# Split input load, deferred constant loads, expert-weight reuse across tiles, and a rebalanced final normalisation

A Trainium2 kernel in raw Bass, reviewed for correctness before it was run.

## The reference

~~~python
import math
import jax, jax.numpy as jnp
from jax import lax
import numpy as np
D_MODEL = 1024
BATCH = 1
SEQ = 512
DEPTH = 1
ATTN_HEADS = 8
ATTN_HEAD_DIM = D_MODEL // 16
ATTN_WIDTH = ATTN_HEADS * ATTN_HEAD_DIM
RET_HEADS = 4
RET_HEAD_DIM = D_MODEL // 8
RET_WIDTH = RET_HEADS * RET_HEAD_DIM
MIX_WIDTH = ATTN_WIDTH + RET_WIDTH
N_IN_SLICES = 7
MOBA_BLOCK = 256
MOBA_TOPK = 3
Q_BLOCK = 128
RET_CHUNK = 256
REL_BUCKETS = 32
REL_MAX_DIST = 128
ROPE_BASE = 10000.0
N_GROUPS = 4
EXPERTS_PER_GROUP = 8
N_EXPERTS = N_GROUPS * EXPERTS_PER_GROUP
D_EXPERT = D_MODEL // 2
TOP_K_INNER = 2
ALPHA = (2.0 * DEPTH) ** 0.25
BETA = (8.0 * DEPTH) ** -0.25
LN_EPS = 1e-5
kernel_name = "hymba_moba_retnet_hmoe_deepnorm"
def layer_norm(x, g, b):
    xf = x.astype(jnp.float32)
    mu = jnp.mean(xf, -1, keepdims=True)
    var = jnp.mean(jnp.square(xf - mu), -1, keepdims=True)
    return ((xf - mu) * lax.rsqrt(var + LN_EPS) * g + b).astype(x.dtype)
def rms_norm(x, g):
    xf = x.astype(jnp.float32)
    return (xf * lax.rsqrt(jnp.mean(jnp.square(xf), -1, keepdims=True) + LN_EPS) * g).astype(x.dtype)
def t5_bucket(dist):
    n = jnp.maximum(dist, 0)
    max_exact = REL_BUCKETS // 2
    nf = jnp.maximum(n, 1).astype(jnp.float32)
    large = max_exact + (jnp.log(nf / max_exact) / math.log(REL_MAX_DIST / max_exact)
                         * (REL_BUCKETS - max_exact)).astype(jnp.int32)
    large = jnp.minimum(large, REL_BUCKETS - 1)
    return jnp.where(n < max_exact, n, large)
def rope(t, pos):
    half = t.shape[-1] // 2
    inv = ROPE_BASE ** (-jnp.arange(half, dtype=jnp.float32) / half)
    ang = pos[:, None].astype(jnp.float32) * inv[None, :]
    cos, sin = jnp.cos(ang), jnp.sin(ang)
    tf = t.astype(jnp.float32)
    t1, t2 = tf[..., :half], tf[..., half:]
    return jnp.concatenate([t1 * cos - t2 * sin, t1 * sin + t2 * cos], -1).astype(t.dtype)
def moba_attention(q, k, v, rel_table):
    B, H, S, Dh = q.shape
    L = MOBA_BLOCK
    nb = S // L
    topk = min(MOBA_TOPK, nb)
    scale = Dh ** -0.5
    k_blk = k.reshape(B, H, nb, L, Dh)
    v_blk = v.reshape(B, H, nb, L, Dh)
    k_mean = jnp.mean(k_blk.astype(jnp.float32), axis=3)
    n_chunks = S // Q_BLOCK
    q_chunks = q.reshape(B, H, n_chunks, Q_BLOCK, Dh).transpose(2, 0, 1, 3, 4)
    table_t = rel_table.astype(jnp.float32).T
    head_idx = jnp.arange(H)[None, :, None, None, None]
    gather = jax.vmap(jax.vmap(lambda kb, idx: kb[idx]))
    def one_chunk(args):
        qc, c = args
        q_pos = c * Q_BLOCK + jnp.arange(Q_BLOCK)
        own = (c * Q_BLOCK) // L
        gate = jnp.einsum('bhqd,bhnd->bhqn', qc.astype(jnp.float32), k_mean)
        gate = jnp.where(jnp.arange(nb) < own, gate, -jnp.inf)
        _, sel = lax.top_k(gate, topk)
        sel_valid = sel < own
        k_sel = gather(k_blk, sel)
        v_sel = gather(v_blk, sel)
        s_sel = jnp.einsum('bhqd,bhqtld->bhqtl', qc, k_sel).astype(jnp.float32) * scale
        k_pos_sel = sel[..., None] * L + jnp.arange(L)
        bucket_sel = t5_bucket(q_pos[None, None, :, None, None] - k_pos_sel)
        s_sel = s_sel + table_t[head_idx, bucket_sel]
        s_sel = jnp.where(sel_valid[..., None], s_sel, -jnp.inf)
        start = own * L
        k_own = lax.dynamic_slice_in_dim(k, start, L, axis=2)
        v_own = lax.dynamic_slice_in_dim(v, start, L, axis=2)
        s_own = jnp.einsum('bhqd,bhld->bhql', qc, k_own).astype(jnp.float32) * scale
        dist_own = q_pos[:, None] - (start + jnp.arange(L))[None, :]
        s_own = s_own + table_t[:, t5_bucket(dist_own)][None]
        s_own = jnp.where(dist_own[None, None] >= 0, s_own, -jnp.inf)
        logits = jnp.concatenate([s_sel.reshape(B, H, Q_BLOCK, topk * L), s_own], -1)
        p = jax.nn.softmax(logits, axis=-1)
        p_sel = p[..., :topk * L].reshape(B, H, Q_BLOCK, topk, L).astype(v.dtype)
        p_own = p[..., topk * L:].astype(v.dtype)
        return (jnp.einsum('bhqtl,bhqtld->bhqd', p_sel, v_sel)
                + jnp.einsum('bhql,bhld->bhqd', p_own, v_own))
    out = lax.map(one_chunk, (q_chunks, jnp.arange(n_chunks)))
    return out.transpose(1, 2, 0, 3, 4).reshape(B, H, S, Dh)
def retention_chunkwise(q, k, v):
    B, H, S, Dk = q.shape
    Dv = v.shape[-1]
    C = RET_CHUNK
    n = S // C
    gammas = 1.0 - jnp.exp(jnp.linspace(math.log(1.0 / 32), math.log(1.0 / 512), H, dtype=jnp.float32))
    log_g = jnp.log(gammas)
    idx = jnp.arange(C, dtype=jnp.float32)
    diff = idx[:, None] - idx[None, :]
    decay_inner = jnp.where(diff[None] >= 0, jnp.exp(jnp.maximum(diff, 0.0)[None] * log_g[:, None, None]), 0.0)
    q_decay = jnp.exp((idx[None, :] + 1.0) * log_g[:, None])[None, :, :, None]
    k_decay = jnp.exp((C - 1.0 - idx[None, :]) * log_g[:, None])[None, :, :, None]
    chunk_decay = jnp.exp(C * log_g)[None, :, None, None]
    def to_chunks(t):
        return t.astype(jnp.float32).reshape(B, H, n, C, t.shape[-1]).transpose(2, 0, 1, 3, 4)
    def step(R, xs):
        qi, ki, vi = xs
        s = jnp.einsum('bhqd,bhkd->bhqk', qi, ki) * decay_inner
        inner = jnp.einsum('bhqk,bhkv->bhqv', s, vi)
        cross = jnp.einsum('bhqd,bhdv->bhqv', qi * q_decay, R)
        R = R * chunk_decay + jnp.einsum('bhkd,bhkv->bhdv', ki * k_decay, vi)
        return R, inner + cross
    R0 = jnp.zeros((B, H, Dk, Dv), jnp.float32)
    _, out = lax.scan(step, R0, (to_chunks(q), to_chunks(k), to_chunks(v)))
    return out.transpose(1, 2, 0, 3, 4).reshape(B, H, S, Dv)
def hybrid_mixer(h, w_in, attn_out_gain, rel_table, w_out):
    B, S, _ = h.shape
    proj = jnp.einsum('bsd,de->bse', h, w_in)
    pad = (-S) % MOBA_BLOCK
    proj = jnp.pad(proj, ((0, 0), (0, pad), (0, 0)))
    Sp = S + pad
    aq, ak, av, rq, rk, rv, rg = jnp.split(proj, N_IN_SLICES, axis=-1)
    def heads(t, nh):
        return t.reshape(B, Sp, nh, -1).transpose(0, 2, 1, 3)
    attn = moba_attention(heads(aq, ATTN_HEADS), heads(ak, ATTN_HEADS), heads(av, ATTN_HEADS), rel_table)
    attn = rms_norm(attn.transpose(0, 2, 1, 3).reshape(B, Sp, ATTN_WIDTH), attn_out_gain)
    pos = jnp.arange(Sp)
    rqh = rope(heads(rq, RET_HEADS), pos)
    rkh = rope(heads(rk, RET_HEADS), pos) * (RET_HEAD_DIM ** -0.5)
    ret = retention_chunkwise(rqh, rkh, heads(rv, RET_HEADS))
    mu = jnp.mean(ret, -1, keepdims=True)
    var = jnp.mean(jnp.square(ret - mu), -1, keepdims=True)
    ret = (ret - mu) * lax.rsqrt(var + LN_EPS)
    ret = ret.transpose(0, 2, 1, 3).reshape(B, Sp, RET_WIDTH)
    ret = (jax.nn.silu(rg.astype(jnp.float32)) * ret).astype(h.dtype)
    cat = jnp.concatenate([attn, ret], -1)[:, :S]
    return jnp.einsum('bse,ed->bsd', cat, w_out)
def hierarchical_moe(x2d, w_rg, b_rg, w_re, b_re, w_gu, w_dn):
    T, D = x2d.shape
    g_prob = jax.nn.softmax((x2d @ w_rg).astype(jnp.float32) + b_rg.astype(jnp.float32), axis=-1)
    g_p, g_idx = lax.top_k(g_prob, 1)
    e_logits = ((x2d @ w_re).astype(jnp.float32) + b_re.astype(jnp.float32)).reshape(T, N_GROUPS, EXPERTS_PER_GROUP)
    e_logits = jnp.take_along_axis(e_logits, jnp.broadcast_to(g_idx[:, :, None], (T, 1, EXPERTS_PER_GROUP)), axis=1)[:, 0]
    e_prob = jax.nn.softmax(e_logits, axis=-1)
    e_p, e_idx = lax.top_k(e_prob, TOP_K_INNER)
    e_p = e_p / jnp.sum(e_p, -1, keepdims=True)
    weights = g_p * e_p
    flat_e = (g_idx * EXPERTS_PER_GROUP + e_idx).reshape(-1)
    order = jnp.argsort(flat_e)
    xs = x2d[order // TOP_K_INNER]
    sizes = jnp.bincount(flat_e, length=N_EXPERTS).astype(jnp.int32)
    gu = lax.ragged_dot(xs, w_gu, sizes)
    hid = jax.nn.silu(gu[:, :D_EXPERT]) * gu[:, D_EXPERT:]
    y = lax.ragged_dot(hid, w_dn, sizes)
    y = jnp.zeros_like(y).at[order].set(y).reshape(T, TOP_K_INNER, D)
    return jnp.sum(y * weights[..., None].astype(y.dtype), axis=1)
def setup_inputs(seed: int = 0) -> dict:
    key = jax.random.key(seed)
    ks = jax.random.split(key, 16)
    f32 = jnp.float32
    x = jax.random.normal(ks[0], (BATCH, SEQ, D_MODEL), f32)
    w_in = jax.random.normal(ks[1], (DEPTH, D_MODEL, N_IN_SLICES * ATTN_WIDTH), f32) * D_MODEL ** -0.5
    col = jnp.arange(N_IN_SLICES * ATTN_WIDTH) // ATTN_WIDTH
    v_cols = (col == 2) | (col == 5)
    w_in = w_in * jnp.where(v_cols, BETA, 1.0).astype(f32)
    attn_out_gain = 1.0 + 0.02 * jax.random.normal(ks[2], (DEPTH, ATTN_WIDTH), f32)
    rel_bias_table = 0.5 * jax.random.normal(ks[3], (REL_BUCKETS, ATTN_HEADS), f32)
    w_out = jax.random.normal(ks[4], (DEPTH, MIX_WIDTH, D_MODEL), f32) * MIX_WIDTH ** -0.5 * BETA
    ln1_g = 1.0 + 0.02 * jax.random.normal(ks[5], (DEPTH, D_MODEL), f32)
    ln1_b = 0.02 * jax.random.normal(ks[6], (DEPTH, D_MODEL), f32)
    w_router_group = jax.random.normal(ks[7], (DEPTH, D_MODEL, N_GROUPS), f32) * D_MODEL ** -0.5
    b_router_group = 0.01 * jax.random.normal(ks[8], (DEPTH, N_GROUPS), f32)
    w_router_expert = jax.random.normal(ks[9], (DEPTH, D_MODEL, N_EXPERTS), f32) * D_MODEL ** -0.5
    b_router_expert = 0.01 * jax.random.normal(ks[10], (DEPTH, N_EXPERTS), f32)
    w_gate_up = jax.random.normal(ks[11], (DEPTH, N_EXPERTS, D_MODEL, 2 * D_EXPERT), f32) * D_MODEL ** -0.5 * BETA
    w_down = jax.random.normal(ks[12], (DEPTH, N_EXPERTS, D_EXPERT, D_MODEL), f32) * D_EXPERT ** -0.5 * BETA
    ln2_g = 1.0 + 0.02 * jax.random.normal(ks[13], (DEPTH, D_MODEL), f32)
    ln2_b = 0.02 * jax.random.normal(ks[14], (DEPTH, D_MODEL), f32)
    return {"x": x, "w_in": w_in, "attn_out_gain": attn_out_gain, "rel_bias_table": rel_bias_table,
            "w_out": w_out, "ln1_g": ln1_g, "ln1_b": ln1_b, "w_router_group": w_router_group,
            "b_router_group": b_router_group, "w_router_expert": w_router_expert,
            "b_router_expert": b_router_expert, "w_gate_up": w_gate_up, "w_down": w_down,
            "ln2_g": ln2_g, "ln2_b": ln2_b}
def reference(x, w_in, attn_out_gain, rel_bias_table, w_out, ln1_g, ln1_b, w_router_group,
              b_router_group, w_router_expert, b_router_expert, w_gate_up, w_down, ln2_g, ln2_b):
    B, S, D = x.shape
    h = x
    for l in range(DEPTH):
        mix = hybrid_mixer(h, w_in[l], attn_out_gain[l], rel_bias_table, w_out[l])
        h = layer_norm(ALPHA * h + mix, ln1_g[l], ln1_b[l])
        ffn = hierarchical_moe(h.reshape(B * S, D), w_router_group[l], b_router_group[l],
                               w_router_expert[l], b_router_expert[l], w_gate_up[l], w_down[l]).reshape(B, S, D)
        h = layer_norm(ALPHA * h + ffn, ln2_g[l], ln2_b[l])
    return h
_drawn_inputs = setup_inputs
def setup_inputs(seed=0):
    import zlib
    import numpy as np
    out = dict(_drawn_inputs(seed))
    spreads = {}
    factors = {'attn_out_gain': 23.628,
     'ln1_b': 2.678,
     'b_router_group': 63.271,
     'b_router_expert': 56.269,
     'ln2_g': 7.446,
     'ln2_b': 7.87}
    for name, (base, spread) in spreads.items():
        noise = np.random.default_rng([zlib.crc32(name.encode()), seed]).standard_normal(out[name].shape)
        drawn = base * np.exp(spread * noise) if base else spread * noise
        out[name] = __import__('jax').numpy.asarray(drawn.astype(out[name].dtype))
    for name, factor in factors.items():
        out[name] = (out[name] * factor).astype(out[name].dtype)
    return out
~~~

## The kernel before

This version passed the check below.

Parts that the change does not touch are left out, as marked.

~~~python
import math
from contextlib import ExitStack
import numpy as np
import concourse.bass as bass
from concourse import mybir
F32 = mybir.dt.float32
F32R = mybir.dt.float32r
U32 = mybir.dt.uint32
I32 = mybir.dt.int32
ALU = mybir.AluOpType
ACT = mybir.ActivationFunctionType
AX = mybir.AxisListType.X
P = 128
SEQ, D = 512, 1024
NT = SEQ // P
KC = D // P
HALF = 512
SLICES = 7
HA, DA = 8, 64
HR, DR = 4, 128
BUCKETS, MAX_DIST = 32, 128
NG, EPG = 4, 8
NE = NG * EPG
DE = 512
ALPHA = 2.0 ** 0.25
EPS = 1e-5
NEG = -1e30
IN_UNITS = SLICES * KC // 2
OUT_UNITS = 2 * KC // 2
FRONT = IN_UNITS + OUT_UNITS
TU = KC + DE // P
RAW = TU
RAW_FRONT = 6
SPLIT = 4
MAXT = 41
PIECE = 32
PIECES = P // PIECE
SKIP = 1 << 20
AQ, AK, AV, RQ, RK, RV, RG = range(SLICES)
STEPS = NT * HA
FIRST = 4 * RQ
ROPE_AT = {(16, 3): 0, (17, 3): 1, (18, 3): 2, (19, 3): 3, (20, 3): 4, (21, 1): 5, (21, 3): 6, (22, 3): 7}
BIAS_AT = 5
RET_FIRST = 4 * (4 * RV + 3) + 1
# ... lines 45 to 53 left out
LINE = 3 * P
def shape_constants():
# ... lines 56 to 58 left out
    ang = np.arange(SEQ, dtype=f)[:, None] * inv[None, :]
    rope = np.stack([np.cos(ang), np.sin(ang)], 1).astype(f)
    gam = f(1) - np.exp(np.linspace(math.log(1 / 32), math.log(1 / 512), HR).astype(f))
    log_g = np.log(gam).astype(f)
# ... lines 63 to 85 left out
    mats[:, -NT:] = r[:, None] + P * np.arange(NT)[None, :]
    return {"c_rope": rope, "c_decay": decay, "c_pick": pick, "c_mats": mats}
def layer_kernel(nc, x, w_in, gain, rel, w_out, ln1_g, ln1_b, w_rg, b_rg, w_re, b_re, w_gu, w_dn,
                 ln2_g, ln2_b, c_rope, c_decay, c_pick, c_mats, out):
    x_d = x[0].rearrange("(i p) d -> i p d", p=P)
    out_d = out[0].rearrange("(i p) d -> i p d", p=P)
    win_d = w_in[0].rearrange("(m c p) (s n) -> s m p c n", c=2, p=P, n=HALF)
    wout_d = w_out[0].rearrange("(m c p) (a n) -> a m p c n", c=2, p=P, n=HALF)
    gu_d = w_gu[0].rearrange("e (c p) n -> e c p n", p=P)
    dn_d = w_dn[0].rearrange("e (c p) n -> e c p n", p=P)
    line_d = nc.dram_tensor("bias_line", (HA, LINE), F32).ap()
    h_d = nc.dram_tensor("h_rows", (SEQ, D), F32).ap()
    y_d = nc.dram_tensor("y_rows", (2 * SEQ, D), F32).ap()
    with ExitStack() as ctx:
        def sb(name, shape, dt=F32):
            return ctx.enter_context(nc.sbuf_tensor(name, shape, dt))
        def sem(name):
            return ctx.enter_context(nc.semaphore(name))
        bank = [ctx.enter_context(nc.psum_tensor(f"bank{i}", [P, HALF], F32)) for i in range(8)]
        h_sb = sb("h_sb", [P, NT, D])
        raw = sb("raw", [P, RAW, D])
        w_hi = sb("w_hi", [P, SPLIT, D], F32R)
        w_lo = sb("w_lo", [P, SPLIT, D], F32R)
# ... lines 109 to 117 left out
        qT = sb("qT", [P, 2, HA // 2, SEQ])
        v_sb = sb("v_sb", [P, NT, HALF])
        rT = sb("rT", [P, 2, HR, SEQ])
        rv_sb = sb("rv_sb", [P, NT, HALF])
        cat = sb("cat", [P, NT, D])
        work = sb("work", [P, 4, HALF])
        gain_b = sb("gain_b", [P, HALF])
        small = sb("small", [P, 128])
        rope = gain_b[:, :].rearrange("p (i a n) -> p i a n", i=NT, a=2)
        bias_t = raw[:, 6:8, :].rearrange("p a (b n) -> p (a b) n", n=2 * P)
        decay_t = raw[:, 8:10, :].rearrange("p a (b n) -> p (a b) n", n=SEQ)
        pick = raw[0:BUCKETS + 1, 10, 0:LINE + P]
        tab = raw[0:BUCKETS + 1, 10, 512:512 + HA]
        line_s = raw[0:HA, 11, 512:512 + LINE]
        turned_t = raw[:, 10:12, :].rearrange("p a (b n) -> p (a b) n", n=2 * P)
        far = small[:, 0:HA]
        hT = qT[:, :, :, :].rearrange("p a b n -> p (a b) n")
        ln1 = rT[:, 1, :, :].rearrange("p (a b) n -> p a (b n)", a=2)
        ln2 = rT[:, 0, :, :].rearrange("p (a b) n -> p a (b n)", a=2)
        xg = v_sb[:, 0:2, :].rearrange("p a n -> p (a n)")
        y_sb = v_sb[:, 2:4, :].rearrange("p a n -> p (a n)")
# ... lines 139 to 142 left out
        NL = NG + NE
# ... lines 144 to 167 left out
            "p (q t) -> p q t", q=PIECES)
        piece_from = room[0:PIECE, 29 * NT * NE:29 * NT * NE + PIECES * MAXT].bitcast(U32).rearrange(
            "p (q t) -> p q t", q=PIECES)
        row_hot = hT[:, 0:2, :].rearrange("p a (n r) -> p (a n) r", r=P)
        tile_hot = hT[:, 2:4, :].rearrange("p a n -> p (a n)")[:, 0:2 * NT * MAXT].rearrange(
            "p (n t) -> p n t", t=MAXT)
        tile_val = hT[:, 4:6, :].rearrange("p a n -> p (a n)")[:, 0:4 * NT * MAXT].rearrange(
            "p (n w t) -> p n w t", w=2, t=MAXT)
        stats = sb("stats", [P, NT, 2, 6])
        mv = sb("mv", [P, NT, 2])
        tlist = sb("tlist", [1, MAXT + 2], I32)
        rows_of = sb("rows_of", [1, MAXT], I32)
        g_idx = sb("g_idx", [PIECE, PIECES], U32)
        s_idx = sb("s_idx", [PIECE, PIECES], U32)
        s_weight = sb("s_weight", [P, 1])
        x_in, mats_in, pick_in, rope_in, decay_in, bias_in, gain_in, router_in, ln1_in, ln2_in = [
            sem(n) for n in ("x_in", "mats_in", "pick_in", "rope_in", "decay_in", "bias_in",
                             "gain_in", "router_in", "ln1_in", "ln2_in")]
        raw_in = [sem(f"raw_in{i}") for i in range(RAW)]
        hi_done, lo_done, split_used = sem("hi_done"), sem("lo_done"), sem("split_used")
        xT_ps, act_hi_ok, act_lo_ok = sem("xT_ps"), sem("act_hi_ok"), sem("act_lo_ok")
        proj_done, proj_out = sem("proj_done"), sem("proj_out")
        roped, rope_ps, rT_ok = sem("roped"), sem("rope_ps"), sem("rT_ok")
        line_ps, line_ok, line_out, far_ok = sem("line_ps"), sem("line_ok"), sem("line_out"), sem("far_ok")
        rs_ps, rs_ok, ro_ps, ro_ok, r_sqrt = (sem(n) for n in ("rs_ps", "rs_ok", "ro_ps", "ro_ok", "r_sqrt"))
        r_var = sem("r_var")
        sc_ps, max_ok, exp_ok, pT_ps, pT_ok, o_ps, o_ok = (
            sem(n) for n in ("sc_ps", "max_ok", "exp_ok", "pT_ps", "pT_ok", "o_ps", "o_ok"))
        rms_var, rms_sqrt, cat_ok, catT_ps = (sem(n) for n in ("rms_var", "rms_sqrt", "cat_ok", "catT_ps"))
        gated, ln_var, ln_sqrt, h_ok, h_out, hT_ps, hT_ok = (
            sem(n) for n in ("gated", "ln_var", "ln_sqrt", "h_ok", "h_out", "hT_ps", "hT_ok"))
        rl_ps, rl_ok, r_exp, m_ok, count_ps, rank_ps, nt_ok, tb_ps, le_ok, hot_ok, list_ps = (
            sem(n) for n in ("rl_ps", "rl_ok", "r_exp", "m_ok", "count_ps", "rank_ps", "nt_ok", "tb_ps", "le_ok",
                             "hot_ok", "list_ps"))
        el_ps, tlist_ok, lists_ok = sem("el_ps"), sem("tlist_ok"), sem("lists_ok")
        g_idx_ok, xg_in, xg_ps, xg_hi, xg_ok = (sem(n) for n in ("g_idx_ok", "xg_in", "xg_ps", "xg_hi", "xg_ok"))
        gu_ps, sig_ok, hid_ok, hidT_ps, hidT_hi_ok, hidT_ok = (
            sem(n) for n in ("gu_ps", "sig_ok", "hid_ok", "hidT_ps", "hidT_hi_ok", "hidT_ok"))
        y_ps, y_ok, ent_cur, y_out = sem("y_ps"), sem("y_ok"), sem("ent_cur"), sem("y_out")
        xg_zero, g_idx_first = sem("xg_zero"), sem("g_idx_first")
        s_idx_ok = sem("s_idx_ok")
        y_in = [sem(f"y_in{i}") for i in range(NT)]
        f_sum, f_var, f_sqrt, f_norm, f_gain, f_ok, f_added, out_sem = (
            sem(n) for n in ("f_sum", "f_var", "f_sqrt", "f_norm", "f_gain", "f_ok", "f_added", "out_sem"))
        dve_seq = sem("dve_seq")
        valid_ok, valid_ps, rows_ok = sem("valid_ok"), sem("valid_ps"), sem("rows_ok")
        bias_ps, bias_ok = sem("bias_ps"), sem("bias_ok")
        block = ctx.enter_context(nc.Block())
        def catT_bank(c):
            return bank[6] if c < 4 else bank[c]
        def raw_slot(u):
            return u % RAW_FRONT
        def unit_view(ring, slot, u):
            return ring[:, slot, :].rearrange("p (c n) -> p c n", c=2)
        @block.sync
        def _(sp):
            for i in range(NT):
                sp.dma_start(h_sb[:, i, :], x_d[i]).then_inc(x_in, 16)
            for u in range(FRONT):
                if u >= RAW_FRONT:
                    sp.wait_ge(lo_done, u - RAW_FRONT + 1)
                s = raw_slot(u)
                src = win_d[u // 4, u % 4] if u < IN_UNITS else wout_d[(u - IN_UNITS) // 4, u % 4]
                sp.dma_start(unit_view(raw, s, u), src).then_inc(raw_in[s], 16)
            sp.wait_ge(ro_ok, HR)
            sp.dma_start(wr[:, :, 0:NG], w_rg[0].rearrange("(c p) n -> p c n", p=P)).then_inc(router_in, 16)
            sp.dma_start(wr[:, :, NG:NL], w_re[0].rearrange("(c p) n -> p c n", p=P)).then_inc(router_in, 16)
            sp.dma_start(br[:, 0:NG], b_rg[0].partition_broadcast(P)).then_inc(router_in, 16)
            sp.dma_start(br[:, NG:NL], b_re[0].partition_broadcast(P)).then_inc(router_in, 16)
            for to, g, b, done in ((ln1, ln1_g, ln1_b, ln1_in), (ln2, ln2_g, ln2_b, ln2_in)):
                sp.dma_start(to[:, 0, :], g[0].partition_broadcast(P)).then_inc(done, 16)
                sp.dma_start(to[:, 1, :], b[0].partition_broadcast(P)).then_inc(done, 16)
            for c in range(TU):
                if c < RAW_FRONT:
                    sp.wait_ge(lo_done, FRONT - RAW_FRONT + c + 1)
                elif c == RAW_FRONT:
                    sp.wait_ge(rs_ok, NT * HR)
                src = gu_d[0, c] if c < KC else dn_d[0, c - KC]
                sp.dma_start(raw[:, c, :], src).then_inc(raw_in[c], 16)
            sp.wait_ge(tlist_ok, 1)
            n_tiles = sp.value_load(tlist[0:1, MAXT:MAXT + 1], min_val=2, max_val=MAXT - 2)
            with sp.Fori(1, n_tiles) as t:
                e = sp.value_load(tlist[0:1, bass.ds(t, 1)], min_val=0, max_val=NE - 1)
                for c in range(TU):
                    sp.wait_ge(lo_done, t * TU + FRONT - TU + c + 1)
                    src = gu_d[bass.ds(e, 1), c] if c < KC else dn_d[bass.ds(e, 1), c - KC]
                    sp.dma_start(raw[:, c, :], src.rearrange("e p n -> (e p) n")).then_inc(raw_in[c], 16)
            sp.wait_ge(y_out, n_tiles * (16 * PIECES) + 16)
            y_rows = y_d.rearrange("(i p j) n -> i p (j n)", p=P, j=2)
            for i in range(NT):
                sp.dma_start(raw[:, 2 * i:2 * i + 2, :].rearrange("p a n -> p (a n)"),
                             y_rows[i]).then_inc(y_in[i], 16)
            for i in range(NT):
                sp.wait_ge(f_ok, i + 1)
                sp.wait_ge(f_added, i + 1)
                sp.dma_start(out_d[i], h_sb[:, i, :]).then_inc(out_sem, 16)
            sp.wait_ge(out_sem, NT * 16)
        @block.tensor
        def _(pe):
            def passes(o, l_hi, l_lo, r_hi, r_lo, start, stop):
                pe.matmul(o, l_hi, r_hi, start=start, stop=False)
                pe.matmul(o, l_lo, r_hi, start=False, stop=False)
                return pe.matmul(o, l_hi, r_lo, start=False, stop=stop)
            pe.wait_ge(mats_in, 16)
            pe.wait_ge(x_in, NT * 16)
            def x_transposes(c):
                if c >= 4:
                    pe.wait_ge(act_lo_ok, c - 3)
                for i in range(NT):
                    mm = pe.transpose(bank[4 + c % 4][:, i * P:(i + 1) * P],
                                      h_sb[:, i, c * P:(c + 1) * P], ident)
                mm.then_inc(xT_ps, 1)
            for c in range(KC - 2):
                x_transposes(c)
            def line_products():
                pe.wait_ge(pick_in, 32)
                pe.wait_ge(line_ok, 1)
                pe.matmul(bank[4][0:HA, 0:LINE], tab, pick[:, 0:LINE], start=True, stop=True)
                pe.matmul(bank[5][:, 0:HA], pick[:, LINE:LINE + P], tab, start=True, stop=True).then_inc(line_ps, 1)
            def bias_tiles():
                pe.wait_ge(bias_in, 16)
                pe.wait_ge(far_ok, 1)
                for k in range(4):
# ... lines 291 to 297 left out
            def rope_transposes(n, turns):
                pe.wait_ge(roped, n + 1)
                bank6_free(turns, n)
                for h in range(HR):
                    mm = pe.transpose(bank[6][:, h * P:(h + 1) * P],
                                      cat[:, n % NT, HALF + h * P:HALF + (h + 1) * P], ident)
                mm.then_inc(rope_ps, 1)
            def scores(n):
# ... lines 306 to 327 left out
            def ret_scores(h, j):
                n = NT * h + j
                if n < 2:
                    pe.wait_ge(max_ok, STEPS - 1 + n)
                    pe.wait_ge(rT_ok, 2 * NT)
                else:
                    pe.wait_ge(rs_ok, n - 1)
                pe.matmul(bank[4 + n % 2][:, 0:SEQ - j * P], rT[:, 1, h, j * P:(j + 1) * P],
                          rT[:, 0, h, j * P:SEQ], start=True, stop=True).then_inc(rs_ps, 1)
            def ret_sums(h):
                if h:
                    pe.wait_ge(ro_ok, h)
                else:
                    pe.wait_ge(o_ok, NT)
                    pe.wait_ge(proj_out, 4 * RV + 4)
# ... lines 343 to 353 left out
            ropes = 0
            for u in range(FRONT):
                s, m = divmod(u, 4)
                pe.wait_ge(lo_done, u + 1)
                if u < 4:
                    pe.wait_ge(act_lo_ok, 2 * u + 2)
# ... lines 360 to 362 left out
                for q in range(4):
                    cut = slice(q * P, (q + 1) * P)
                    to = bank[4 + q] if s == SLICES + 1 else bank[q]
                    if m == 0 and s and s <= SLICES:
                        pe.wait_ge(proj_out, 4 * (s - 1) + q + 1)
                    for cc in range(2):
                        k = 2 * m + cc
                        first, last = k == 0, k == KC - 1
                        if s in (AQ, AK):
                            mm = passes(to[:, :], wh[:, cc, cut], wl[:, cc, cut],
                                        act_hi[:, k, :], act_lo[:, k, :], first, last)
                        else:
                            mm = passes(to[:, :], act_hi[:, k, cut], act_lo[:, k, cut],
                                        wh[:, cc, :], wl[:, cc, :], first, last)
# ... lines 377 to 417 left out
            for i in range(NT):
# ... lines 419 to 427 left out
                if i == 0:
                    pe.wait_ge(router_in, 64)
                pe.wait_ge(hT_ok, 2 * i + 2)
                for c in range(KC):
# ... lines 432 to 468 left out
            with pe.Fori(0, n_tiles) as t:
# ... lines 470 to 478 left out
                for c in range(KC - 2):
                    pe.wait_ge(lo_done, t * TU + FRONT + c + 1)
                    gate_up(c, 0)
                    gate_up(c, 1).then_inc(split_used, 1)
                pe.wait_ge(lo_done, t * TU + FRONT + KC)
                gate_up(KC - 2, 0)
                gate_up(KC - 1, 0).then_inc(gu_ps, 1)
# ... lines 486 to 496 left out
                for k in range(4):
                    if k == 1:
                        turn_hidden(1)
                    if k % 2 == 0:
                        pe.wait_ge(hidT_ok, t * 2 + k // 2 + 1)
                    pe.wait_ge(lo_done, t * TU + FRONT + KC + k + 1)
                    slot = (FRONT + KC + k) % SPLIT
                    cut = slice(k * P, (k + 1) * P)
# ... lines 505 to 510 left out
        def _(dve):
# ... lines 512 to 516 left out
            def split_lo(u):
                dve.wait_ge(hi_done, u + 1)
                dve.tensor_tensor(w_lo[:, u % SPLIT, :], raw[:, raw_slot(u), :],
                                  w_hi[:, u % SPLIT, :].bitcast(F32), ALU.subtract).then_inc(lo_done, 1)
            def act_lo_of(n):
                c = n % KC
# ... lines 523 to 574 left out
            def decayed(h, j):
                n = NT * h + j
                if n == 0:
                    dve.wait_ge(decay_in, 16)
                dve.wait_ge(rs_ps, n + 1)
                if j == 0 and h:
                    dve.wait_ge(ro_ps, h)
                dve.tensor_tensor(work[:, j, 0:SEQ - j * P], bank[4 + n % 2][:, 0:SEQ - j * P],
                                  decay_t[:, h, 0:SEQ - j * P], ALU.mult).then_inc(rs_ok, 1)
            rcol = small[:, 32:32 + 4]
            def group_norm(h):
# ... lines 586 to 607 left out
            def rms_normed():
                dve.wait_ge(rms_sqrt, 1)
                step(dve.reciprocal(small[:, 92:96], small[:, 88:92]))
                dve.wait_ge(gain_in, 16)
                for i in range(NT):
                    dve.scalar_tensor_tensor(out=cat[:, i, 0:HALF], in0=cat[:, i, 0:HALF],
# ... lines 614 to 626 left out
            for u in range(FRONT):
                for q in range(4):
# ... lines 629 to 633 left out
                    if u // 4 in (RQ, RK) and u % 4 == 3:
                        if u == 4 * RQ + 3 and q == 0:
                            dve.wait_ge(rope_in, 16)
                        rope_rows(u // 4, q)
                    if n is not None and n >= HA + 1 and (n - 1) % HA == 0:
# ... lines 639 to 667 left out
            def normed(i, g_b, root, done):
# ... lines 669 to 672 left out
                dve.scalar_tensor_tensor(out=h_sb[:, i, :], in0=h_sb[:, i, :], scalar=small[:, 108 + i:109 + i],
                                         in1=g_b[:, 1, :], op0=ALU.mult, op1=ALU.add).then_inc(done, 1)
            dve.wait_ge(ln1_in, 32)
            for i in range(NT):
                step(mixed(1, i))
# ... lines 678 to 680 left out
            def weights_lo(c, t):
                s = (FRONT + c) % SPLIT
                dve.wait_ge(hi_done, t * TU + FRONT + c + 1)
                dve.tensor_tensor(w_lo[:, s, :], raw[:, c, :], w_hi[:, s, :].bitcast(F32),
                                  ALU.subtract).then_inc(lo_done, 1)
            for c in range(SPLIT):
                weights_lo(c, 0)
            dve.wait_ge(rl_ps, 1)
            dve.wait_ge(router_in, 64)
            step(dve.tensor_tensor(logit, bank[2][:, 0:NT * NL].rearrange("p (i e) -> p i e", i=NT),
                                   br.unsqueeze(1).to_broadcast([P, NT, NL]), ALU.add))
# ... lines 692 to 789 left out
            dve.wait_ge(el_ps, 1)
            step(dve.tensor_scalar(tlist[0:1, 0:MAXT], bank[7][0:1, 0:MAXT], float(NE - 1), None, ALU.min))
            dve.tensor_copy(tlist[0:1, MAXT:MAXT + 1], bank[7][0:1, MAXT:MAXT + 1]).then_inc(tlist_ok, 1)
            dve.wait_ge(tlist_ok, 1)
            n_tiles = dve.value_load(tlist[0:1, MAXT:MAXT + 1], min_val=2, max_val=MAXT - 2)
            dve.wait_ge(list_ps, 1)
            step(dve.tensor_scalar(valid, bank[2][:, 0:MAXT], 0.0, None, ALU.is_gt))
# ... lines 797 to 812 left out
            def expert(t, first):
                def hidden_lo(a):
                    dve.wait_ge(hidT_hi_ok, t * 2 + a + 1)
                    cut = slice(a * 256, (a + 1) * 256)
                    dve.tensor_tensor(hidT_lo[:, cut], bank[6 + a][:, 0:256], hidT_hi[:, cut].bitcast(F32),
                                      ALU.subtract).then_inc(hidT_ok, 1)
                for c in range(first, TU - 2):
                    weights_lo(c, t)
                for a in range(2):
                    dve.wait_ge(sig_ok, t * 2 + a + 1)
                    cut = slice(a * 256, (a + 1) * 256)
                    dve.tensor_tensor(hid[:, cut], sig[:, cut], bank[a][:, 256:512],
                                      ALU.mult).then_inc(hid_ok, 1)
                hidden_lo(0)
                weights_lo(TU - 2, t)
                hidden_lo(1)
                weights_lo(TU - 1, t)
                tokens_lo(t * 2 + 2)
            expert(0, SPLIT)
            with dve.Fori(1, n_tiles) as t:
                expert(t, 0)
            def summed(i):
                dve.wait_ge(y_in[i], 16)
                yr = raw[:, 2 * i:2 * i + 2, :]
                step(dve.scalar_tensor_tensor(out=h_sb[:, i, :], in0=h_sb[:, i, :], scalar=ALPHA,
                                              in1=yr[:, 0, :], op0=ALU.mult, op1=ALU.add))
                step(dve.tensor_tensor(h_sb[:, i, :], h_sb[:, i, :], yr[:, 1, :], ALU.add))
                half_sums(i, 0)
                step(half_sums(i, 1))
                variance(i, f_var)
            def root_and_shift(i):
                dve.wait_ge(f_sqrt, i + 1)
                step(dve.reciprocal(small[:, 108 + i:109 + i], small[:, 104 + i:105 + i]))
                dve.scalar_tensor_tensor(out=small[:, 112 + i:113 + i], in0=mv[:, i, 0:1], scalar=-1.0,
                                         in1=small[:, 108 + i:109 + i], op0=ALU.mult,
                                         op1=ALU.mult).then_inc(f_sum, 1)
            def scaled(i):
                dve.wait_ge(f_norm, i + 1)
                dve.tensor_tensor(h_sb[:, i, :], h_sb[:, i, :], ln2[:, 0, :], ALU.mult).then_inc(f_gain, 1)
                dve.wait_ge(f_gain, i + 1)
                dve.tensor_tensor(h_sb[:, i, 0:HALF], h_sb[:, i, 0:HALF], ln2[:, 1, 0:HALF],
                                  ALU.add).then_inc(f_ok, 1)
            dve.wait_ge(ln2_in, 32)
            for i in range(NT):
                summed(i)
                root_and_shift(i)
                if i:
                    scaled(i - 1)
            scaled(NT - 1)
        @block.scalar
        def _(act):
            act.dma_start(mats[:, :], c_mats).then_inc(mats_in, 16)
            act.dma_start(pick, c_pick).then_inc(pick_in, 16)
            act.wait_ge(line_ok, 1)
            act.dma_start(tab[0:BUCKETS, :], rel).then_inc(pick_in, 16)
            act.dma_start(rope, c_rope.rearrange("(i p) a n -> p i a n", p=P)).then_inc(rope_in, 16)
            act.dma_start(decay_t, c_decay).then_inc(decay_in, 16)
            def split_hi(u):
                s = raw_slot(u)
                act.wait_ge(raw_in[s], 16 * (u // RAW_FRONT + 1))
                if u >= SPLIT:
                    act.wait_ge(split_used, u - SPLIT + 1)
                act.activation(w_hi[:, u % SPLIT, :], raw[:, s, :], ACT.Copy).then_inc(hi_done, 1)
            def act_hi_of(n):
                c = n % KC
                act.wait_ge(xT_ps, n + 1)
                b = bank[4 + c % 4] if n < KC else catT_bank(c)
                act.activation(act_hi[:, c, :], b[:, :], ACT.Copy).then_inc(act_hi_ok, 1)
            for n in range(KC):
                act_hi_of(n)
                if n % 2 and n < 2 * RAW_FRONT - 6:
                    split_hi(n // 2)
# ... lines 885 to 889 left out
            def slice_out(s, b):
                if b < 3:
                    act.wait_ge(proj_done, 3 * s + b + 1)
                else:
                    act.wait_ge(split_used, 4 * s + 4)
                o, f = {AQ: (qT[:, 0, b, :], ACT.Copy), AK: (qT[:, 1, b, :], ACT.Copy),
# ... lines 896 to 914 left out
            for u in range(FRONT):
                for q in range(4):
                    if q == 0 and 3 <= u + 3 < FRONT:
                        split_hi(u + 3)
                    if (u, q) in ROPE_AT:
                        rotated(ROPE_AT[u, q])
                    n = attention_step(u, q)
                    if n is not None and n < STEPS:
                        exponentials(n)
                    if n is not None and 1 <= n <= STEPS:
                        turned_probs(n - 1)
                    if u % 4 == 3 and u // 4 in (AQ, AK, AV, RV, RG):
                        slice_out(u // 4, q)
                    if retention_sums(u, q) is not None:
                        act.wait_ge(r_var, retention_sums(u, q) + 1)
                        act.activation(small[:, 20:24], small[:, 16:20], ACT.Sqrt).then_inc(r_sqrt, 1)
                    if (u, q) == (IN_UNITS - 4, 2):
                        act.wait_ge(rms_var, 1)
                        act.activation(small[:, 88:92], small[:, 84:88], ACT.Sqrt).then_inc(rms_sqrt, 1)
                    if u == IN_UNITS - 2:
                        act_hi_of(KC + q)
                if u == 2:
                    act.wait_ge(line_ok, 2)
                    act.dma_start(line_d, line_s).then_inc(line_out, 16)
                if u == 3:
                    act.wait_ge(line_out, 16)
                    act.dma_start(turned_t, bass.AP(tensor=line_d.tensor, offset=line_d.offset,
                                                    ap=[[1, P], [LINE, HA], [1, 2 * P]])).then_inc(bias_in, 16)
                if u == BIAS_AT:
                    for k in range(4):
                        act.wait_ge(bias_ps, k + 1)
                        act.activation(bias_t[:, 2 * k:2 * k + 2, :],
                                       bank[4 + k][:, :].rearrange("p (h n) -> p h n", h=2),
                                       ACT.Copy).then_inc(bias_ok, 1)
                if u == 4 * RV:
                    act.wait_ge(roped, 2 * NT)
                    act.dma_start(gain_b[:, :], gain[0].partition_broadcast(P)).then_inc(gain_in, 16)
                if u == IN_UNITS + 1:
                    for c in range(4, KC):
# ... lines 954 to 959 left out
            def weights_hi(c, t):
                s = (FRONT + c) % SPLIT
                before_it = FRONT // RAW_FRONT if c < RAW_FRONT else 0
                act.wait_ge(raw_in[c], t * 16 + 16 * (before_it + 1))
                act.wait_ge(split_used, t * TU + FRONT + c - SPLIT + 1)
                act.activation(w_hi[:, s, :], raw[:, c, :], ACT.Copy).then_inc(hi_done, 1)
            for i in range(NT):
                act.wait_ge(ln_var, i + 1)
# ... lines 968 to 982 left out
            def expert(t, first):
                def hidden_hi(a):
                    act.wait_ge(hidT_ps, t * 2 + a + 1)
                    act.activation(hidT_hi[:, a * 256:(a + 1) * 256], bank[6 + a][:, 0:256],
                                   ACT.Copy).then_inc(hidT_hi_ok, 1)
                for c in range(first, TU - 2):
                    weights_hi(c, t)
                    if c == 3:
                        rows_out(t)
                act.wait_ge(gu_ps, t + 1)
                act.activation(sig[:, 0:256], bank[0][:, 0:256], ACT.Silu).then_inc(sig_ok, 1)
                act.wait_ge(split_used, t * TU + FRONT + KC)
                act.activation(sig[:, 256:512], bank[1][:, 0:256], ACT.Silu).then_inc(sig_ok, 1)
                hidden_hi(0)
                weights_hi(TU - 2, t)
                hidden_hi(1)
                weights_hi(TU - 1, t)
                tokens_hi(None, t + 1)
            def rows_out(n):
                act.wait_ge(split_used, n * TU + FRONT)
                act.wait_ge(ent_cur, n)
                for a in range(2):
                    ins = act.activation(y_sb[:, a * HALF:(a + 1) * HALF], bank[2 + a][:, :], ACT.Copy,
                                         scale=s_weight[:, 0:1])
                ins.then_inc(y_ok, 1)
            act.wait_ge(tlist_ok, 1)
            n_tiles = act.value_load(tlist[0:1, MAXT:MAXT + 1], min_val=2, max_val=MAXT - 2)
            tokens_hi(None, 0)
            expert(0, SPLIT)
            with act.Fori(1, n_tiles) as t:
                expert(t, 0)
            rows_out(n_tiles)
            for i in range(NT):
                act.wait_ge(f_var, i + 1)
                act.activation(small[:, 104 + i:105 + i], small[:, 100 + i:101 + i], ACT.Sqrt).then_inc(f_sqrt, 1)
                act.wait_ge(f_sum, i + 1)
                act.activation(h_sb[:, i, :], h_sb[:, i, :], ACT.Identity, bias=small[:, 112 + i:113 + i],
                               scale=small[:, 108 + i:109 + i]).then_inc(f_norm, 1)
        @block.gpsimd
        def _(pool):
            for n in range(2 * NT):
                s, i = RQ + n // NT, n % NT
                o = cat[:, i, HALF:D].rearrange("p (h a n) -> p h a n", h=HR, a=2)
                x1 = rv_sb[:, i, :].rearrange("p (h a n) -> p h a n", h=HR, a=2)
                pool.wait_ge(proj_out, 4 * s + i + 1)
# ... lines 1028 to 1031 left out
            for i in range(NT):
                pool.wait_ge(h_ok, i + 1)
                pool.dma_start(h_d.rearrange("(i p) n -> i p n", p=P)[i], h_sb[:, i, :]).then_inc(h_out, 16)
            pool.wait_ge(tlist_ok, 1)
            n_tiles = pool.value_load(tlist[0:1, MAXT:MAXT + 1], min_val=2, max_val=MAXT - 2)
            pool.wait_ge(h_out, NT * 16)
            pool.wait_ge(rows_ok, 1)
# ... lines 1039 to 1042 left out
            def for_pieces(n_rows, copy, done):
                copy(0)
                for q in range(1, PIECES):
                    with pool.If(n_rows > q * PIECE):
                        copy(q)
                    with pool.Else():
                        pool.inc_swdge_sem([done], [16])
            def gather(t, index_ok, count):
                n_rows = pool.value_load(rows_of[0:1, bass.ds(t, 1)], min_val=0, max_val=P)
                pool.tensor_copy(g_idx[:, :], piece_from[:, :, bass.ds(t, 1)].rearrange("p q t -> p (q t)")
                                 ).then_inc(index_ok, 1)
                pool.wait_ge(h_out, NT * 16)
                pool.wait_ge(index_ok, count)
                def copy(q):
                    pool.indirect_dma_start(
                        out=xg[q * PIECE:(q + 1) * PIECE, :], out_offset=None, in_=h_d,
                        in_offset=bass.IndirectOffsetOnAxis(ap=g_idx[:, q:q + 1], axis=0),
                        bounds_check=last_token, oob_is_err=False).then_inc(xg_in, 16)
                for_pieces(n_rows, copy, xg_in)
# ... lines 1062 to 1066 left out
            gather(1, g_idx_ok, 1)
            with pool.Fori(0, n_tiles) as t:
                pool.wait_ge(y_out, t * (16 * PIECES) + 16)
                pool.wait_ge(lists_ok, 1)
                n_rows = pool.value_load(rows_of[0:1, bass.ds(t, 1)], min_val=0, max_val=P)
                pool.tensor_copy(s_weight[:, :], weight[:, bass.ds(t, 1)]
                                 ).then_inc(ent_cur, 1)
                pool.wait_ge(xg_ps, t + 2)
                gather(t + 2, g_idx_ok, t + 2)
                pool.wait_ge(y_ok, t + 2)
                pool.tensor_copy(s_idx[:, :], piece_to[:, :, bass.ds(t, 1)].rearrange("p q t -> p (q t)")
                                 ).then_inc(s_idx_ok, 1)
                pool.wait_ge(lists_ok, 1)
                pool.wait_ge(s_idx_ok, t + 2)
                def copy(q):
                    pool.indirect_dma_start(
                        out=y_d, out_offset=bass.IndirectOffsetOnAxis(ap=s_idx[:, q:q + 1], axis=0),
                        in_=y_sb[q * PIECE:(q + 1) * PIECE, :], in_offset=None, bounds_check=last_row,
                        oob_is_err=False).then_inc(y_out, 16)
                for_pieces(n_rows, copy, y_out)
            for i in range(NT):
                pool.wait_ge(f_gain, i + 1)
                pool.tensor_tensor(h_sb[:, i, HALF:D], h_sb[:, i, HALF:D], ln2[:, 1, HALF:D],
                                   ALU.add).then_inc(f_added, 1)
_INS = ["x", "w_in", "attn_out_gain", "rel_bias_table", "w_out", "ln1_g", "ln1_b", "w_router_group",
        "b_router_group", "w_router_expert", "b_router_expert", "w_gate_up", "w_down", "ln2_g", "ln2_b"]
_CONSTS = ["c_rope", "c_decay", "c_pick", "c_mats"]
def kernel(**inputs):
    import numpy as _np
    import concourse.bacc as _bacc
    from concourse import mybir as _mybir
    from concourse.bass_utils import run_bass_kernel_spmd as _run
    nc = _bacc.Bacc("TRN2", target_bir_lowering=False, num_devices=1)
    arrays, args = {}, []
    consts = shape_constants()
    for name in _INS + _CONSTS:
        a = _np.ascontiguousarray(inputs[name] if name in _INS else consts[name])
        arrays[f"in_{name}_dram"] = a
        args.append(nc.dram_tensor(f"in_{name}_dram", a.shape, _mybir.dt.from_np(a.dtype), kind="ExternalInput").ap())
    out = nc.dram_tensor("out_0_dram", (1, SEQ, D), _mybir.dt.float32, kind="ExternalOutput").ap()
# ... lines 1107 to 1110 left out
~~~

## The change

The change shortens the kernel at its start, in the expert loop and at its end. The input arrives in two column halves so that transposes can begin after the first, and the rope and decay constants are loaded later to leave early DMA bandwidth to the weights. In the expert loop, a tile with the same expert as the previous one keeps the weights already in `raw`, and the sync engine raises the `raw_in` semaphores itself in place of twelve loads. At the end, GpSimd takes half of the expert-row sum and most of the final bias add, which relieves the Vector engine.

~~~diff
--- before.py
+++ after.py
@@ -179,10 +179,11 @@
         rows_of = sb("rows_of", [1, MAXT], I32)
         g_idx = sb("g_idx", [PIECE, PIECES], U32)
         s_idx = sb("s_idx", [PIECE, PIECES], U32)
         s_weight = sb("s_weight", [P, 1])
-        x_in, mats_in, pick_in, rope_in, decay_in, bias_in, gain_in, router_in, ln1_in, ln2_in = [
-            sem(n) for n in ("x_in", "mats_in", "pick_in", "rope_in", "decay_in", "bias_in",
+        x_in = [sem(f"x_in{a}") for a in range(2)]
+        mats_in, pick_in, rope_in, decay_in, bias_in, gain_in, router_in, ln1_in, ln2_in = [
+            sem(n) for n in ("mats_in", "pick_in", "rope_in", "decay_in", "bias_in",
                              "gain_in", "router_in", "ln1_in", "ln2_in")]
         raw_in = [sem(f"raw_in{i}") for i in range(RAW)]
         hi_done, lo_done, split_used = sem("hi_done"), sem("lo_done"), sem("split_used")
         xT_ps, act_hi_ok, act_lo_ok = sem("xT_ps"), sem("act_hi_ok"), sem("act_lo_ok")
@@ -206,10 +207,10 @@
         y_ps, y_ok, ent_cur, y_out = sem("y_ps"), sem("y_ok"), sem("ent_cur"), sem("y_out")
         xg_zero, g_idx_first = sem("xg_zero"), sem("g_idx_first")
         s_idx_ok = sem("s_idx_ok")
         y_in = [sem(f"y_in{i}") for i in range(NT)]
-        f_sum, f_var, f_sqrt, f_norm, f_gain, f_ok, f_added, out_sem = (
-            sem(n) for n in ("f_sum", "f_var", "f_sqrt", "f_norm", "f_gain", "f_ok", "f_added", "out_sem"))
+        f_sum, f_var, f_sqrt, f_norm, f_gain, f_ok, f_added, y_added, out_sem = (
+            sem(n) for n in ("f_sum", "f_var", "f_sqrt", "f_norm", "f_gain", "f_ok", "f_added", "y_added", "out_sem"))
         dve_seq = sem("dve_seq")
         valid_ok, valid_ps, rows_ok = sem("valid_ok"), sem("valid_ps"), sem("rows_ok")
         bias_ps, bias_ok = sem("bias_ps"), sem("bias_ok")
         block = ctx.enter_context(nc.Block())
@@ -220,10 +221,12 @@
         def unit_view(ring, slot, u):
             return ring[:, slot, :].rearrange("p (c n) -> p c n", c=2)
         @block.sync
         def _(sp):
-            for i in range(NT):
-                sp.dma_start(h_sb[:, i, :], x_d[i]).then_inc(x_in, 16)
+            for a in range(2):
+                for i in range(NT):
+                    cols = slice(a * HALF, (a + 1) * HALF)
+                    sp.dma_start(h_sb[:, i, cols], x_d[i][:, cols]).then_inc(x_in[a], 16)
             for u in range(FRONT):
                 if u >= RAW_FRONT:
                     sp.wait_ge(lo_done, u - RAW_FRONT + 1)
                 s = raw_slot(u)
@@ -247,20 +250,26 @@
             sp.wait_ge(tlist_ok, 1)
             n_tiles = sp.value_load(tlist[0:1, MAXT:MAXT + 1], min_val=2, max_val=MAXT - 2)
             with sp.Fori(1, n_tiles) as t:
                 e = sp.value_load(tlist[0:1, bass.ds(t, 1)], min_val=0, max_val=NE - 1)
-                for c in range(TU):
-                    sp.wait_ge(lo_done, t * TU + FRONT - TU + c + 1)
-                    src = gu_d[bass.ds(e, 1), c] if c < KC else dn_d[bass.ds(e, 1), c - KC]
-                    sp.dma_start(raw[:, c, :], src.rearrange("e p n -> (e p) n")).then_inc(raw_in[c], 16)
+                last_e = sp.value_load(tlist[0:1, bass.ds(t - 1, 1)], min_val=0, max_val=NE - 1)
+                with sp.If(e > last_e):
+                    for c in range(TU):
+                        sp.wait_ge(lo_done, t * TU + FRONT - TU + c + 1)
+                        src = gu_d[bass.ds(e, 1), c] if c < KC else dn_d[bass.ds(e, 1), c - KC]
+                        sp.dma_start(raw[:, c, :], src.rearrange("e p n -> (e p) n")).then_inc(raw_in[c], 16)
+                with sp.Else():
+                    for c in range(TU):
+                        sp.sem_inc(raw_in[c], 16)
             sp.wait_ge(y_out, n_tiles * (16 * PIECES) + 16)
             y_rows = y_d.rearrange("(i p j) n -> i p (j n)", p=P, j=2)
             for i in range(NT):
                 sp.dma_start(raw[:, 2 * i:2 * i + 2, :].rearrange("p a n -> p (a n)"),
                              y_rows[i]).then_inc(y_in[i], 16)
             for i in range(NT):
-                sp.wait_ge(f_ok, i + 1)
                 sp.wait_ge(f_added, i + 1)
+                if i == NT - 1:
+                    sp.wait_ge(f_ok, 1)
                 sp.dma_start(out_d[i], h_sb[:, i, :]).then_inc(out_sem, 16)
             sp.wait_ge(out_sem, NT * 16)
         @block.tensor
         def _(pe):
@@ -268,10 +277,12 @@
                 pe.matmul(o, l_hi, r_hi, start=start, stop=False)
                 pe.matmul(o, l_lo, r_hi, start=False, stop=False)
                 return pe.matmul(o, l_hi, r_lo, start=False, stop=stop)
             pe.wait_ge(mats_in, 16)
-            pe.wait_ge(x_in, NT * 16)
+            pe.wait_ge(x_in[0], NT * 16)
             def x_transposes(c):
+                if c == 4:
+                    pe.wait_ge(x_in[1], NT * 16)
                 if c >= 4:
                     pe.wait_ge(act_lo_ok, c - 3)
                 for i in range(NT):
                     mm = pe.transpose(bank[4 + c % 4][:, i * P:(i + 1) * P],
@@ -832,12 +843,13 @@
             with dve.Fori(1, n_tiles) as t:
                 expert(t, 0)
             def summed(i):
                 dve.wait_ge(y_in[i], 16)
+                dve.wait_ge(y_added, i + 1)
                 yr = raw[:, 2 * i:2 * i + 2, :]
                 step(dve.scalar_tensor_tensor(out=h_sb[:, i, :], in0=h_sb[:, i, :], scalar=ALPHA,
                                               in1=yr[:, 0, :], op0=ALU.mult, op1=ALU.add))
-                step(dve.tensor_tensor(h_sb[:, i, :], h_sb[:, i, :], yr[:, 1, :], ALU.add))
+                step(dve.tensor_tensor(h_sb[:, i, 0:HALF], h_sb[:, i, 0:HALF], yr[:, 1, 0:HALF], ALU.add))
                 half_sums(i, 0)
                 step(half_sums(i, 1))
                 variance(i, f_var)
             def root_and_shift(i):
@@ -848,11 +860,12 @@
                                          op1=ALU.mult).then_inc(f_sum, 1)
             def scaled(i):
                 dve.wait_ge(f_norm, i + 1)
                 dve.tensor_tensor(h_sb[:, i, :], h_sb[:, i, :], ln2[:, 0, :], ALU.mult).then_inc(f_gain, 1)
-                dve.wait_ge(f_gain, i + 1)
-                dve.tensor_tensor(h_sb[:, i, 0:HALF], h_sb[:, i, 0:HALF], ln2[:, 1, 0:HALF],
-                                  ALU.add).then_inc(f_ok, 1)
+                if i == NT - 1:
+                    dve.wait_ge(f_gain, i + 1)
+                    dve.tensor_tensor(h_sb[:, i, 0:HALF], h_sb[:, i, 0:HALF], ln2[:, 1, 0:HALF],
+                                      ALU.add).then_inc(f_ok, 1)
             dve.wait_ge(ln2_in, 32)
             for i in range(NT):
                 summed(i)
                 root_and_shift(i)
@@ -864,10 +877,8 @@
             act.dma_start(mats[:, :], c_mats).then_inc(mats_in, 16)
             act.dma_start(pick, c_pick).then_inc(pick_in, 16)
             act.wait_ge(line_ok, 1)
             act.dma_start(tab[0:BUCKETS, :], rel).then_inc(pick_in, 16)
-            act.dma_start(rope, c_rope.rearrange("(i p) a n -> p i a n", p=P)).then_inc(rope_in, 16)
-            act.dma_start(decay_t, c_decay).then_inc(decay_in, 16)
             def split_hi(u):
                 s = raw_slot(u)
                 act.wait_ge(raw_in[s], 16 * (u // RAW_FRONT + 1))
                 if u >= SPLIT:
@@ -932,8 +943,11 @@
                         act.wait_ge(rms_var, 1)
                         act.activation(small[:, 88:92], small[:, 84:88], ACT.Sqrt).then_inc(rms_sqrt, 1)
                     if u == IN_UNITS - 2:
                         act_hi_of(KC + q)
+                if u == 6:
+                    act.dma_start(rope, c_rope.rearrange("(i p) a n -> p i a n", p=P)).then_inc(rope_in, 16)
+                    act.dma_start(decay_t, c_decay).then_inc(decay_in, 16)
                 if u == 2:
                     act.wait_ge(line_ok, 2)
                     act.dma_start(line_d, line_s).then_inc(line_out, 16)
                 if u == 3:
@@ -1083,11 +1097,19 @@
                         out=y_d, out_offset=bass.IndirectOffsetOnAxis(ap=s_idx[:, q:q + 1], axis=0),
                         in_=y_sb[q * PIECE:(q + 1) * PIECE, :], in_offset=None, bounds_check=last_row,
                         oob_is_err=False).then_inc(y_out, 16)
                 for_pieces(n_rows, copy, y_out)
-            for i in range(NT):
+            def y_sum(i):
+                yr = raw[:, 2 * i:2 * i + 2, HALF:D]
+                pool.wait_ge(y_in[i], 16)
+                pool.tensor_tensor(yr[:, 0, :], yr[:, 0, :], yr[:, 1, :], ALU.add).then_inc(y_added, 1)
+            y_sum(0)
+            for i in range(NT):
+                if i < NT - 1:
+                    y_sum(i + 1)
                 pool.wait_ge(f_gain, i + 1)
-                pool.tensor_tensor(h_sb[:, i, HALF:D], h_sb[:, i, HALF:D], ln2[:, 1, HALF:D],
+                cols = slice(0 if i < NT - 1 else HALF, D)
+                pool.tensor_tensor(h_sb[:, i, cols], h_sb[:, i, cols], ln2[:, 1, cols],
                                    ALU.add).then_inc(f_added, 1)
 _INS = ["x", "w_in", "attn_out_gain", "rel_bias_table", "w_out", "ln1_g", "ln1_b", "w_router_group",
         "b_router_group", "w_router_expert", "b_router_expert", "w_gate_up", "w_down", "ln2_g", "ln2_b"]
 _CONSTS = ["c_rope", "c_decay", "c_pick", "c_mats"]
~~~

## The check

The check is the build for the chip, then a run in the instruction-level simulator with its race detector on. The run must end, and the outputs must be finite and agree with the reference within bounds. The ways it can end:

A. it passes
B. a data race: two accesses to the same memory (SBUF, PSUM or DRAM) that nothing orders, a PSUM bank conflict among them
C. a semaphore race: a wait that different increments can meet, or an increment or clear that is not ordered with a wait and can change what the wait sees
D. deadlock or hang: instructions wait on each other for ever, whether the build finds the cycle, the simulator stops, or the run times out
E. NaN or inf turns up in an output or on the way
F. wrong values: finite, but they differ from the reference by more than the check allows
G. a read of memory that was never written or still holds another tile's data, or an access out of bounds
H. the build refuses the kernel: no space, an operand or instruction that the hardware rules do not allow, or a check of the builder such as low-precision accumulation
I. the chip stops the program with an error

## The review, before the run

**Expert loop, `raw` and `raw_in` (highest risk).** SP writes `raw[:, c, :]` by DMA. ACT reads it in `weights_hi` after `act.wait_ge(raw_in[c], t * 16 + 16 * (before_it + 1))`, and DVE reads it after `hi_done`. Before the change, the load for tile t waited for `lo_done` of tile t-1 on the same chunk. At most one increment of 16 was therefore outstanding per `raw_in[c]`, and the previous wait had already been passed.

The new `Else` branch runs `sp.sem_inc(raw_in[c], 16)` with no wait at all. It waits neither for the previous load to land nor for ACT to have passed its previous wait.

Take tile 4 with a new expert and tile 5 with the same one.
- For c = 11, `before_it` is 0, so `raw_in[11]` stands at 64 after tile 3.
- ACT's wait for tile 4 is 4*16+16 = 80.
- SP issues tile 4's last load once `lo_done` shows tile 3's chunk 11 consumed. It then enters trip 5, makes two register loads and a branch, and adds 16 to every `raw_in[c]`.
- `raw_in[11]` can now reach 80 while the 512 KiB load has not landed. Chunks issued shortly before it are exposed in the same way.

The wait for tile 4 can thus be met by the DMA's 16 or by SP's 16. SP continuing after `dma_start` does not mean that the data has arrived. The Trainium skill ("DMA: Bandwidth & Descriptors") warns that early increments sharing a semaphore can fill a wait before the earlier transfer lands. ACT may reach chunk 11 late enough to read good data, but nothing orders it.

Trip 1 has the same fault against the tile-0 preload of chunks 4–11, since SP waits only for `tlist_ok`, not for those loads or ACT's waits.

The totals are right: each trip adds 16 either way, so no hang follows. Reusing the data is also sound, because nothing else writes `raw` between tiles. The fault lies in when the increment happens.

The branch needs an expert with more than 128 of the 1024 assignments. The enlarged router biases (about 0.63 and 0.56 in spread) make that plausible but not certain. If it never occurs, only the safe `If` path runs.

**Input halves.** Each `x_in[a]` gets 4*16 = 64, and PE waits for all 64. Chunks 0–3 lie in columns 0–511, and `if c == 4` precedes the first read of the other half. Safe.

**Rope and decay loads.** They move to ACT's u = 6. The first waits are at DVE u = 15 (`rope_in`) and at the retention stage (`decay_in`). `raw` 8:10 does not overlap the front ring 0–5, `bias_t` 6:8 or slots 10–11. `gain_b` is reloaded only after `roped`. Safe, with no cycle.

**Row sums.** Pool waits `y_in[i]`, adds the right halves in place and raises `y_added`; DVE waits `i + 1`. The right half becomes ALPHA*h+(y0+y1), and the left half keeps its second add. Each column receives each row once.

**Pool and DVE order at the end.** Pool runs sums 0 and 1, waits `f_gain` 1, adds 0, then sums 2. DVE raises `f_gain` 1 in `scaled(0)`, after `summed(1)` and before `summed(2)`. The same holds for tile 3. No deadlock.

**Output.** For i < 3, pool adds all 1024 columns and SP waits `f_added`. For i = 3 the halves are separate, and SP waits both `f_added` 4 and `f_ok` 1. Safe.

**Final reuse of `raw`.** SP still waits for the full `y_out`, which follows the last weight reads through PE, ACT and Pool. Safe.

**Build and bounds.** `t - 1` starts at 0. The change adds two semaphores. A plain `sem_inc` by 16 on a DMA semaphore is a small builder risk.

Least trust: the unguarded `Else` increments. A semaphore check should fire no later than a memory check on `raw`.

A 31%, B 13%, C 46%, D 2%, E 1%, F 3%, G 1%, H 3%, I 0%.

Forecast: C

## The result

The version failed with a semaphore race.

~~~text
SemaphoreRace: SP (I-298) increments semaphore 111:raw_in0 from 384 to 400 and is not ordered after Activation (I-3962)'s wait for it >= 384, which can be met by SP (I-208) (incremented it to 384) and also by this update: on hardware the wait may pass after either.
~~~

## The repair

A later version passed the same check. Against the failing version:

~~~diff
--- before.py
+++ after.py
@@ -253,18 +253,19 @@
                 e = sp.value_load(tlist[0:1, bass.ds(t, 1)], min_val=0, max_val=NE - 1)
                 last_e = sp.value_load(tlist[0:1, bass.ds(t - 1, 1)], min_val=0, max_val=NE - 1)
                 with sp.If(e > last_e):
                     for c in range(TU):
                         sp.wait_ge(lo_done, t * TU + FRONT - TU + c + 1)
                         src = gu_d[bass.ds(e, 1), c] if c < KC else dn_d[bass.ds(e, 1), c - KC]
                         sp.dma_start(raw[:, c, :], src.rearrange("e p n -> (e p) n")).then_inc(raw_in[c], 16)
                 with sp.Else():
                     for c in range(TU):
+                        sp.wait_ge(lo_done, t * TU + FRONT - TU + c + 1)
                         sp.sem_inc(raw_in[c], 16)
             sp.wait_ge(y_out, n_tiles * (16 * PIECES) + 16)
             y_rows = y_d.rearrange("(i p j) n -> i p (j n)", p=P, j=2)
             for i in range(NT):
                 sp.dma_start(raw[:, 2 * i:2 * i + 2, :].rearrange("p a n -> p (a n)"),
                              y_rows[i]).then_inc(y_in[i], 16)
             for i in range(NT):
                 sp.wait_ge(f_added, i + 1)
                 if i == NT - 1:
~~~

## Why

**The lines.** A tile whose expert equals the previous one takes the new branch:

`with sp.Else():` / `for c in range(TU):` / `sp.sem_inc(raw_in[c], 16)`

No wait stands before the increment. The `If` branch keeps `sp.wait_ge(lo_done, t * TU + FRONT - TU + c + 1)` before each load.

**The arithmetic of the message.**
- `FRONT` is 28 + 8 = 36, so `before_it` is 36 // 6 = 6 for c = 0. ACT's wait for tile t on `raw_in[0]` is 16t + 112.
- A wait for 384 is therefore tile 17.
- Six front loads and the tile-0 preload bring `raw_in[0]` to 112, and each SP trip adds 16. SP trip 17 raises it from 368 to 384, and trip 18 raises it from 384 to 400.
- Inside SP's loop only two instructions raise `raw_in[0]`: the load in `If` and the `sem_inc` in `Else`. The message names two different SP instructions for two successive trips, so one is the load and the other is the `sem_inc`.
- The load cannot be the unordered one, because it waits on `lo_done`. So I-208 is the load of trip 17 and I-298 is the `sem_inc` of trip 18.

**Why nothing orders them.** The last `lo_done` wait in SP's trip 17 is for c = 11: 17·12 + 36 − 12 + 12 = 240. That value means chunk 11 of tile 16 has been split. ACT reaches its tile-17 wait on `raw_in[0]` only after its work on that chunk. So when SP enters trip 18, nothing has shown that this wait was passed.

From 368, either +16 reaches 384. The load's increment means that data has landed. The `sem_inc` means only that SP has executed a branch. The wait can therefore be met by either, which is what the checker says.

**The repair.** The added line puts the same `lo_done` wait before each `sem_inc`. For trip 18 and c = 0 it waits for 18·12 + 36 − 12 + 1 = 241, which is chunk 0 of tile 17.
- DVE raises that `lo_done` in `weights_lo` after `dve.wait_ge(hi_done, ...)`.
- ACT raises that `hi_done` in `weights_hi` after `act.wait_ge(raw_in[c], ...)`.
- So ACT has passed its wait for 384 before SP can add the next 16. Only the landed load could have met it.

The same chain holds for every chunk and trip, including several repeats in a row.

This is a cure and not only silence. When the next tile's wait for 400 is met by `sem_inc`, the data is known to have landed already, because the wait for 384 came first. The repair is this one line, and the version with it passed.

**What has nothing to do with it.** The split `x_in`, the later rope and decay loads, `y_sum` with `y_added`, and the changed `f_ok` wait are not touched by the repair diff. The version containing them passed.

**Not settled.** The message describes one conflict. Whether an earlier repeat occurred, whether other chunks would have been reported next, and whether any wrong value followed are not shown.

## On a chip

Yes, it can do harm: if `sem_inc` lands before the load's increments, ACT's wait can pass before the data has landed, and ACT then copies stale or half-landed weights, which can give wrong outputs without an error. This rests on the code and on the Trainium skill ("DMA: Bandwidth & Descriptors"), which reports stale reads when increments other than a transfer's own fill its count. In the reported pair of increments the load came first (384, then 400), and no chip run is shown.

## The review in hindsight

The forecast was right, and so was the cause. The deciding step was to compare the two branches: "It waits neither for the previous load to land nor for ACT to have passed its previous wait." The review then put numbers to it, with `raw_in[11]` at 64 and a wait for 80 that the load's 16 or SP's 16 can meet. The tool's message has the same shape on `raw_in0`, with a wait for 384 that by the count above is reached from 368. The review also kept the right totals apart from the wrong timing, and so excluded a hang.

The worked example was narrower than the review's own statement, which covers every `raw_in[c]`. It worked the case at c = 11 and added that "Chunks issued shortly before it are exposed in the same way." The report fell on c = 0, the chunk issued first. All twelve chunks are unordered, since the last `lo_done` SP has seen (240 in trip 17) belongs to tile 16, while every tile-17 wait of ACT comes later. Counting that one value in the `If` branch would have shown it. It changed nothing in the forecast.

The doubt whether any expert fills more than one tile was fair. The message shows that the `Else` branch was taken in the checked run.

## What to carry to other kernels

When a branch skips a transfer and raises its semaphore by hand to keep the count, check that it also keeps the waits that stood before the transfer, or others that give the same order. Right totals show that each count can be reached, but they do not order the increments: take the consumer's wait value and ask whether the stand-in increment alone can reach it while the earlier transfer is in flight. Having issued a DMA is no evidence that it has landed, so program order after the issue is not a guard; the guard that passed here is a signal from behind the consumer's wait.
